# A change to a kernel

A Trainium2 kernel in Tile for eight cores. Each change is traced through the code before it is run; then its result is given, and at the end why.

## The inputs

From the reference program:

~~~python
D_MODEL = 1024
BATCH = 1
SEQ = 256
DEPTH = 2
D_MIX = D_MODEL
CONV_DIM = D_MIX // 4
CONV_K = 3
MLA_HEADS = 8
MLA_NOPE = 64
MLA_ROPE = 32
MLA_V = 64
MLA_Q_RANK = 384
MLA_KV_RANK = 256
LRU_DIM = D_MIX // 4
LRU_BLOCKS = 4
LRU_BW = LRU_DIM // LRU_BLOCKS
LRU_CONV_K = 4
LRU_C = 8.0
ROPE_THETA = 10000.0
Q_BLOCK = 128
D_FF = 3584
N_EXPERTS = 8
TOP_K = 2
N_DENSE = (DEPTH + 1) // 2
N_MOE = DEPTH // 2
DN_ALPHA = (2.0 * DEPTH) ** 0.25
DN_BETA = (8.0 * DEPTH) ** -0.25
LN_EPS = 1e-5
RMS_EPS = 1e-6
IN_SPLITS = (CONV_DIM, CONV_DIM, CONV_DIM, MLA_Q_RANK, MLA_KV_RANK, MLA_ROPE, LRU_DIM, LRU_DIM)
D_IN = sum(IN_SPLITS)
MIX_SPLITS = (CONV_DIM, MLA_HEADS * MLA_V, LRU_DIM)
kernel_name = "hymba_style_conv_mla_rglru_moe_encoder"
~~~

The reference program's inputs, by name, type and shape, before any split over the cores:

~~~text
x: bfloat16 [1, 256, 1024]
ln_in_g: bfloat16 [1024]
ln_in_b: bfloat16 [1024]
w_in: bfloat16 [2, 1024, 1952]
conv_w: bfloat16 [2, 3, 256]
q_norm_g: bfloat16 [2, 384]
w_uq: bfloat16 [2, 384, 768]
kv_norm_g: bfloat16 [2, 256]
w_ukv: bfloat16 [2, 256, 1024]
lru_conv_w: bfloat16 [2, 4, 256]
lru_conv_b: bfloat16 [2, 256]
lru_wa: bfloat16 [2, 2, 4, 64, 64]
lru_ba: bfloat16 [2, 2, 256]
lru_wi: bfloat16 [2, 2, 4, 64, 64]
lru_bi: bfloat16 [2, 2, 256]
lru_lam: bfloat16 [2, 2, 256]
mix_norm_g: bfloat16 [2, 1024]
w_out: bfloat16 [2, 1024, 1024]
ln1_g: bfloat16 [2, 1024]
ln1_b: bfloat16 [2, 1024]
dense_w_gate: bfloat16 [1, 1024, 3584]
dense_w_up: bfloat16 [1, 1024, 3584]
dense_w_down: bfloat16 [1, 3584, 1024]
moe_w_router: bfloat16 [1, 1024, 8]
moe_w_gate: bfloat16 [1, 8, 1024, 3584]
moe_w_up: bfloat16 [1, 8, 1024, 3584]
moe_w_down: bfloat16 [1, 8, 3584, 1024]
ln2_g: bfloat16 [2, 1024]
ln2_b: bfloat16 [2, 1024]
~~~

## The kernel

This version passes the check below. Parts that the changes do not touch are left out, as marked.

~~~python
import ml_dtypes
import numpy as np
from concourse import bass, mybir
F32 = mybir.dt.float32
F16 = mybir.dt.float16
BF16 = mybir.dt.bfloat16
I32 = mybir.dt.int32
ALU = mybir.AluOpType
AF = mybir.ActivationFunctionType
AX = mybir.AxisListType
GROUPS = [list(range(8))]
ALL8 = ("core_a", "core_b", "hbm")
ALPHA = float((2.0 * 2) ** 0.25)
SCALE = float(96 ** -0.5)
def input_shard_spec():
    return {
        "x": (None, ALL8, None),
        "conv_w": (None, None, ALL8),
        "w_uq": (None, None, ALL8),
        "w_ukv": (None, None, ALL8),
        "lru_wa": (None, None, ("core_a", "core_b"), None, "hbm"),
        "lru_wi": (None, None, ("core_a", "core_b"), None, "hbm"),
# ... lines 23 to 53 left out
def kernel(tc, ins, outs):
    nc = tc.nc
    V, S, G, T, Q = nc.vector, nc.scalar, nc.gpsimd, nc.tensor, nc.sync
# ... lines 57 to 64 left out
    def sync_dep(a, b):
        tc.add_manual_dep(
            a.ins, b.ins.name,
            mybir.DependencyInfo(mybir.DependencyClass.Sync, mybir.DependencyReason.DATA),
            reason="pacing",
        )
    from contextlib import ExitStack
    with ExitStack() as es:
        wp = es.enter_context(tc.sbuf_pool(name="wp", bufs=1))
        cp = es.enter_context(tc.sbuf_pool(name="cp", bufs=1))
        bk = es.enter_context(tc.sbuf_pool(name="bk", bufs=1))
        pp = es.enter_context(tc.psum_pool(name="pp", bufs=7))
        pw = es.enter_context(tc.psum_pool(name="pw", bufs=1))
        def ps(dt=F32, n=512):
            return pp.tile([128, n], dt, name="psb", tag="psb")
        mxs = ExitStack()
        wk = mxs.enter_context(tc.sbuf_pool(name="mx", bufs=1))
        def r128(ap):
            return ap.rearrange("(k c) -> k c", c=128)
        xin = cp.tile([32, 1024], BF16, name="xin")
        Q.dma_start(out=xin[:], in_=ins["x"][0])
        identb = cp.tile([128, 128], BF16, name="identb")
        Q.dma_start(out=identb[:], in_=bdr[:, :])
        cones = cp.tile([128, 128], F32, name="cones")
        S.dma_start(out=cones[:], in_=cdr[:, 0:128])
        pr0 = cp.tile([16, 128], BF16, name="pr0")
        S.dma_start(out=pr0[0:8, :], in_=r128(ins["ln_in_g"][:]))
        S.dma_start(out=pr0[8:16, :], in_=r128(ins["ln_in_b"][:]))
        identh = cp.tile([128, 128], F16, name="identh")
        cf = cp.tile([128, 512], F32, name="cf")
        rope = wk.tile([128, 512], F32, name="rope")
        ropeo = wk.tile([64, 32], F32, name="ropeo")
        pr = cp.tile([128, 128], BF16, name="pr")
        pr2 = cp.tile([48, 128], BF16, name="pr2")
        epsb = cp.tile([128, 3], F32, name="epsb")
# ... lines 100 to 103 left out
        state = {"gate": None}
        def gate(*insts):
            state["gate"] = insts
        def ld(out_ap, in_ap, q=None):
            d = (q or Q).dma_start(out=out_ap, in_=in_ap)
            for g_ in state["gate"] or ():
                sync_dep(d, g_)
            return d
        W = [dict() for _ in range(2)]
        def load_lat(l):
            win = ins["w_in"][l].rearrange("(k p) c -> p k c", p=128)
            W[l]["lat"] = []
            for i in range(2):
                t = wp.tile([128, 4, 704], BF16, name="lat%d_%d" % (l, i), tag="D%d" % (3 + i))
                ld(t[:, :, 0:672], win[:, 4 * i:4 * i + 4, 768:1440], Q)
                G.tensor_copy(t[:, :, 672:688], t[:, :, 656:672])
                G.tensor_copy(t[:, :, 688:704], t[:, :, 640:656])
                W[l]["lat"].append(t)
        def load_mixer(l, mid=None):
            w = W[l]
            win = ins["w_in"][l].rearrange("(k p) c -> p k c", p=128)
            z = w["z"] = wk.tile([128, 8, 224], BF16, name="z%d" % l)
# ... lines 126 to 129 left out
            uq_ = w["uq"] = wk.tile([128, 3, 128], BF16, name="uq%d" % l)
            ld(uq_[:, :, 0:96], ins["w_uq"][l].rearrange("(k p) c -> p k c", p=128))
            w["ukv"] = wk.tile([128, 2, 128], BF16, name="ukv%d" % l)
            ld(w["ukv"][:], ins["w_ukv"][l].rearrange("(k p) c -> p k c", p=128))
            hb = (pid % 2) * 32
            for nm in ("lru_wa", "lru_wi"):
                t = wk.tile([96, 2, 32], BF16, name=nm + str(l))
# ... lines 137 to 144 left out
        def load_wout(l, halves=(0, 1), mid=None):
            wo = ins["w_out"][l]
            W[l].setdefault("out", [])
            for i in halves:
                t = wp.tile([128, 4, 1024], BF16, name="wout%d_%d" % (l, i), tag="D%d" % (5 + i))
                W[l]["out"].append(t)
                if i == 0 and mid:
                    mid(t)
                    continue
                ld(t[0:64], wo[256 + 256 * i:512 + 256 * i].rearrange("(r p) d -> p r d", p=64))
                ld(t[64:96], wo[128 * i:128 * i + 128].rearrange("(r p) d -> p r d", p=32))
                ld(t[96:128], wo[768 + 128 * i:896 + 128 * i].rearrange("(r p) d -> p r d", p=32))
# ... lines 157 to 162 left out
        for j, nm in enumerate(("lru_ba", "lru_bi", "lru_lam")):
            G.dma_start(out=pr2[10 + 2 * j:12 + 2 * j, 0:64], in_=ins[nm][:, :, :].rearrange("l d c -> l (d c)"))
        G.dma_start(out=pr2[16:22, 64:96], in_=ins["conv_w"][:, :, :].rearrange("l k c -> (l k) c"))
        G.dma_start(out=pr2[32:38, :], in_=ins["q_norm_g"][:, :].rearrange("l (k c) -> (l k) c", c=128))
        G.dma_start(out=pr2[38:42, :], in_=ins["kv_norm_g"][:, :].rearrange("l (k c) -> (l k) c", c=128))
        def late_params():
            for i, nm in enumerate(("ln1_g", "ln1_b", "ln2_g", "ln2_b")):
                ld(pr[16 + 16 * i:32 + 16 * i, :], ins[nm][:, :].rearrange("l (k c) -> (l k) c", c=128))
            for l in range(2):
                mg = ins["mix_norm_g"][l]
                rows = pr[90 + 8 * l:98 + 8 * l, :]
                ld(rows[:, 0:64], mg[256:768].rearrange("(r c) -> r c", c=64))
                ld(rows[:, 64:96], mg[0:256].rearrange("(r c) -> r c", c=32))
                ld(rows[:, 96:128], mg[768:1024].rearrange("(r c) -> r c", c=32))
        def transpose_params():
            pt_ps = ps(BF16, 1024)
            T.transpose(pt_ps[0:128, 0:128], pr[:], identb[:])
            V.tensor_copy(pt[:], pt_ps[:, 0:128])
        wr = cp.tile([128, 8, 8], BF16, name="wr")
        qmask = cp.tile([128, 128], F32, name="qmask")
        gq = cp.tile([128, 256], BF16, name="gq")
        bq = cp.tile([128, 256], BF16, name="bq")
# ... lines 185 to 187 left out
        dg = wp.tile([128, 8, 448], BF16, name="dg", tag="D0")
        du = wp.tile([128, 8, 448], BF16, name="du", tag="D1")
        dd = wp.tile([112, 4, 1024], BF16, name="dd", tag="D2")
        mg_t, mu_t = {}, {}
        def load_ff(which, j, pool=None):
            ts, src, nm = ((mg_t, gsrc, "mg"), (mu_t, usrc, "mu"))[which]
            t = (pool or wp).tile([128, 8, 512], BF16, name="%s%d" % (nm, j))
            ts[j] = t
            for hf in range(2):
                ld(t[:, 4 * hf:4 * hf + 4, :], src[:, 4 * hf:4 * hf + 4, 512 * j:512 * j + 512])
        pt = cp.tile([128, 128], F32, name="pt")
        pt2 = cp.tile([128, 48], F32, name="pt2")
        pin = cp.tile([128, 16], F32, name="pin")
        x0 = wk.tile([128, 8, 32], F32, name="x0", tag="uu")
        def load_x0():
            xp_ = ps(BF16, 1024)
            for k in range(8):
                xi = T.transpose(xp_[:, 32 * k:32 * k + 32], xin[:, 128 * k:128 * k + 128], identb[0:32, 0:32])
            warm(3, xi)
            V.tensor_copy(x0[:].rearrange("p k t -> p (k t)"), xp_[:, 0:256])
        def load_pin(after):
            pp_ = ps(BF16, 1024)
            T.transpose(pp_[:, 0:16], pr0[:], identb[0:16, 0:16])
            order(S.copy(pin[:], pp_[:, 0:16]), after)
        def params(mm, dve):
            order(V.tensor_copy(pr2[0:10, 32:64], pr2[0:10, 0:32]), dve)
            pt_ps = ps(BF16, 1024)
            order(T.transpose(pt_ps[0:128, 0:48], pr2[:], identb[0:48, 0:48]), mm)
            V.tensor_copy(pt2[:], pt_ps[:, 0:48])
        LN_EPS, RMS_EPS, TINY = (epsb[:, i:i + 1] for i in range(3))
        table = {"ins": None}
        wps = pw.tile([128, 512], F32, name="wps")
        def warm(n, after=None):
            for _ in range(n):
                m = T.matmul(wps[:], identb[:], identb[:].unsqueeze(1).to_broadcast([128, 4, 128]), start=True, stop=True)
                if after is not None:
                    order(m, after)
                after = m
            return after
        def order(a, b):
            tc.add_manual_dep(
                a.ins, b.ins.name,
                mybir.DependencyInfo(mybir.DependencyClass.NoSync, mybir.DependencyReason.DATA),
                reason="activation table order",
            )
        def use_table(name, after=()):
            p = S.preload_act_table_set(name)
            for a in after:
                order(p, a)
            if table["ins"] is not None:
                order(p, table["ins"])
            table["ins"] = p
        def act(*a, **k):
            i = S.activation(*a, **k)
            if table["ins"] is not None:
                order(i, table["ins"])
            return i
        def power(dst, src, eps, p, scale=1.0):
            act(dst, src, AF.Ln, bias=eps, scale=scale)
            return act(dst, dst, AF.Exp, scale=p)
        LNT, TANHT = "natural_log_exp_and_others", "exp_and_others"
        use_table(LNT)
        ones_d = cones[:]
        ones1, gmask, iota, tri = (cf[:, 128 * i:128 * i + 128] for i in range(4))
        cosT, sinT = rope[64:96, 0:256], rope[64:96, 256:512]
        coso, sino = ropeo[0:32, :], ropeo[32:64, :]
        sp = cp.tile([64, 8], F32, name="sp")
        def decay_rates():
            lam = pt2[0:64, 14:16]
            nl, e, w1, d1, ln, mk = (cp.tile([64, 2], F32, name="sp%d" % i) for i in range(6))
            S.activation(nl[:], lam, AF.Abs)
            act(e[:], nl[:], AF.Exp, scale=-1.0)
            V.tensor_scalar(out=w1[:], in0=e[:], scalar1=1.0, scalar2=None, op0=ALU.add)
            V.tensor_scalar(out=d1[:], in0=w1[:], scalar1=1.0, scalar2=None, op0=ALU.subtract)
            V.tensor_scalar(out=mk[:], in0=d1[:], scalar1=0.0, scalar2=None, op0=ALU.is_equal)
            last = act(ln[:], w1[:], AF.Ln)
            V.tensor_add(ln[:], ln[:], mk[:])
            V.tensor_add(d1[:], d1[:], mk[:])
            V.reciprocal(d1[:], d1[:])
            V.tensor_mul(ln[:], ln[:], d1[:])
            V.tensor_mul(ln[:], ln[:], e[:])
            V.tensor_scalar(out=nl[:], in0=lam, scalar1=-1.0, scalar2=0.0, op0=ALU.mult, op1=ALU.max)
            V.tensor_add(ln[:], ln[:], nl[:])
            V.tensor_scalar(out=sp[:, 0:2], in0=ln[:], scalar1=2.0, scalar2=None, op0=ALU.mult)
            V.tensor_scalar(out=sp[:, 6:8], in0=ln[:], scalar1=-4.0, scalar2=None, op0=ALU.mult)
            V.tensor_scalar(out=sp[:, 2:6], in0=pt2[0:64, 10:14], scalar1=0.5, scalar2=None, op0=ALU.mult)
            return last
        xall = cp.tile([128, 8, 256], F16, name="xall", tag="ex0")
        lall = wk.tile([128, 8, 384], F16, name="lall")
        yall = wk.tile([128, 8, 32], F32, name="yall")
        def xchg(dst, src, stream, **kw):
            with tc.collective(replica_groups=GROUPS, shared_outs=[dst[:]], sems=1, stream=stream) as cc:
                inc = cc.remote_dma_broadcast_einops(dst[:], src[:], remote_sem=cc.sems[0], **kw)
                cc.wait_inc(cc.sems[0], inc, acquire=[dst[:]])
        def bc(ap, shape, axis):
            return ap.unsqueeze(axis).to_broadcast(shape)
        def layer_norm(r, g, b, nm, then=None, planes=None, mid=None, hot=0):
            st = bk.tile([128, 2, 32], F32, name="ln_st")
            sq = bk.tile([128, 8, 32], F32, name="ln_sq")
            sqi = S.activation(sq[:], r[:], AF.Square)
            if mid:
                mid(sqi)
            V.tensor_reduce(out=st[:, 0, :], in_=r[:].rearrange("p k t -> p t k"), axis=AX.X, op=ALU.add)
            V.tensor_reduce(out=st[:, 1, :], in_=sq[:].rearrange("p k t -> p t k"), axis=AX.X, op=ALU.add)
            p_ = ps()
            warm(hot, T.matmul(p_[:, 0:64], ones_d, st[:].rearrange("p a t -> p (a t)"), start=True, stop=True))
            m2 = bk.tile([128, 2, 32], F32, name="ln_m2")
            S.activation(m2[:, 0], p_[:, 0:32], AF.Square)
            V.tensor_tensor(m2[:, 1], p_[:, 32:64], m2[:, 0], ALU.subtract)
            rs = bk.tile([128, 32], F32, name="ln_rs")
            last = power(rs[:], m2[:, 1], LN_EPS, -0.5)
            if then:
                use_table(then, [last])
            c = bk.tile([128, 8, 32], F32, name="ln_c")
            sh = [128, 8, 32]
            V.tensor_tensor(c[:], r[:], bc(p_[:, 0:32], sh, 1), ALU.subtract)
            V.tensor_tensor(c[:], c[:], bc(g, sh, 2), ALU.mult)
            V.tensor_tensor(c[:], c[:], bc(rs[:], sh, 1), ALU.mult)
            xh = bk.tile([128, 8, 32], F16, name="xh", bufs=2)
            state["ln"] = V.tensor_tensor(xh[:], c[:], bc(b, sh, 2), ALU.add)
            if planes is None:
                xo = bk.tile([128, 8, 32], F32, name="x_" + nm, tag="xres", bufs=2)
                G.tensor_tensor(xo[:], c[:], bc(b, sh, 2), ALU.add)
                return xo, xh
            xo = bk.tile([128, 8, 32], F32, name="x_" + nm, tag="xres", bufs=2)
            V.tensor_tensor(xo[:], c[:], bc(b, sh, 2), ALU.add)
            return xo, xh
        def mixer(l, x, xh, after_x, after_l, after_y, pre=None):
            w = W[l]
            xchg(xall, xh[:].rearrange("p k t -> p (k t)"), "x", repeat="R p f -> S p R f")
            xl = wk.tile([128, 8, 32], F16, name="xl")
            gate(state["ln"])
            after_x()
            xli = V.tensor_sub(xl[:], x[:], xh[:])
            lp = ps()
            for b in range(6):
                m = 128 if b < 5 else 64
                n = 0
                for pl in (xh, xl):
                    for k in range(8):
                        li = T.matmul(lp[0:m, 32 * b:32 * b + 32], w["lat"][k // 4][:, k % 4, 128 * b:128 * b + m], pl[:, k, :], start=(n == 0), stop=(n == 15))
# ... lines 329 to 331 left out
            st = wk.tile([128, 2, 32], F32, name="lat_st")
            sq = wk.tile([128, 5, 32], F32, name="lat_sq", tag="uu")
            lpv = lp[:, 0:192].rearrange("p (b t) -> p b t", b=6)
            S.activation(sq[:, 0:3], lpv[:, 0:3], AF.Square, scale=float((1024 / 384) ** 0.5))
            S.activation(sq[:, 3:5], lpv[:, 3:5], AF.Square, scale=2.0)
            V.tensor_reduce(out=st[:, 0, :], in_=sq[:, 0:3].rearrange("p k t -> p t k"), axis=AX.X, op=ALU.add)
# ... lines 338 to 340 left out
            rs = wk.tile([128, 2, 32], F32, name="lat_rs")
# ... lines 342 to 345 left out
            ln_ = wk.tile([128, 6, 32], F32, name="lat_n", tag="rt")
            sh = [128, 3, 32]
            V.tensor_tensor(ln_[:, 0:3], lpv[:, 0:3], bc(pt2[:, 32 + 3 * l:35 + 3 * l], sh, 2), ALU.mult)
            sh2 = [128, 2, 32]
            V.tensor_tensor(ln_[:, 3:5], lpv[:, 3:5], bc(pt2[:, 38 + 2 * l:40 + 2 * l], sh2, 2), ALU.mult)
            V.memset(ln_[:, 5, :], 0.0)
            kr = wk.tile([32, 2, 32], F32, name="kr")
            V.tensor_tensor(kr[:, 0], lp[0:32, 160:192], coso, ALU.mult)
            V.tensor_tensor(kr[:, 1], lp[32:64, 160:192], sino, ALU.mult)
            V.tensor_add(ln_[0:32, 5], kr[:, 0], kr[:, 1])
            V.tensor_tensor(ln_[:, 0:3], ln_[:, 0:3], bc(rs[:, 0], sh, 1), ALU.mult)
            V.tensor_tensor(ln_[:, 3:5], ln_[:, 3:5], bc(rs[:, 1], sh2, 1), ALU.mult)
            lw = wk.tile([128, 2, 6, 32], F16, name="lw")
            V.tensor_copy(lw[:, 0], ln_[:])
# ... lines 360 to 367 left out
            for k in range(8):
                zi = T.matmul(zA[:, 0:256], w["z"][:, k, 0:128], xall[:, :, 32 * k:32 * k + 32], start=(k == 0), stop=(k == 7))
            warm(5, zi)
            Y = wk.tile([128, 256], F32, name="Y")
            t1, t2, t3, t4, t5, t6 = (wk.tile([128, 260], F32, name="mt%d" % i) for i in range(6))
            xp = wk.tile([96, 260], F32, name="xp")
            V.memset(xp[:, 0:1], 0.0)
            V.memset(xp[:, 257:260], 0.0)
            S.copy(xp[:, 1:257], zB[0:96, 0:256])
            xc = wk.tile([96, 256], F32, name="xc")
            xc16 = wk.tile([96, 256], F16, name="xc16")
            V.tensor_scalar(out=xc[:], in0=xp[:, 0:256], scalar1=pt2[0:96, 4 * l:4 * l + 1], scalar2=pt2[0:96, 8 + l:9 + l], op0=ALU.mult, op1=ALU.add)
            for k in range(1, 4):
                V.scalar_tensor_tensor(out=xc[:], in0=xp[:, k:k + 256], scalar=pt2[0:96, 4 * l + k:4 * l + k + 1], in1=xc[:], op0=ALU.mult, op1=ALU.add)
            S.copy(xc16[:], xc[:])
            gp = ps()
            T.matmul(gp[0:64, 0:256], w["lru_wa"][:].rearrange("p d c -> p (d c)"), xc16[:], start=True, stop=True)
            T.matmul(gp[0:64, 256:512], w["lru_wi"][:].rearrange("p d c -> p (d c)"), xc16[:], start=True, stop=True)
            ta, ti, sv, aa, sq2 = (t[0:64, 0:256] for t in (t1, t2, t3, t5, t6))
            uu = wk.tile([64, 256], F32, name="uu", tag="uu")
            th = [act(ta, gp[0:64, 0:256], AF.Tanh, scale=0.5, bias=sp[:, 2 + l:3 + l])]
            th += [act(sv, ta, AF.Tanh, scale=sp[:, l:l + 1], bias=sp[:, l:l + 1])]
            th += [act(ti, gp[0:64, 256:512], AF.Tanh, scale=0.5, bias=sp[:, 4 + l:5 + l])]
            th += [act(aa, ta, AF.Exp, scale=sp[:, 6 + l:7 + l], bias=sp[:, 6 + l:7 + l])]
            gl, gs, gt = t1[:, 0:256], t2[:, 0:256], t3[:, 0:256]
            r_ = slice(96, 128)
            S.mul(gl[r_, :], zA[r_, 0:256], 0.25)
            S.activation(gs[r_, :], zA[r_, 0:256], AF.Square)
            V.tensor_scalar(out=gs[r_, :], in0=gs[r_, :], scalar1=0.044715, scalar2=1.0, op0=ALU.mult, op1=ALU.add)
            V.tensor_tensor(gs[r_, :], gs[r_, :], gl[r_, :], ALU.mult)
            th += [act(gt[r_, :], gs[r_, :], AF.Tanh, scale=4 * 0.7978845608028654)]
            V.scalar_tensor_tensor(out=uu[:], in0=ti, scalar=1.0, in1=xc[0:64, :], op0=ALU.add, op1=ALU.mult)
            V.scalar_tensor_tensor(out=uu[:], in0=aa, scalar=1.0, in1=uu[:], op0=ALU.add, op1=ALU.mult)
            V.scalar_tensor_tensor(out=gl[r_, :], in0=gt[r_, :], scalar=1.0, in1=gl[r_, :], op0=ALU.add, op1=ALU.mult)
            A, B, cb, tc_ = t1, t2[:, 0:256], t3[:, 0:256], t4[:, 0:256]
            V.memset(A[64:96, 0:1], 0.0)
            V.memset(A[64:96, 257:260], 0.0)
            S.copy(B[64:96, :], zA[32:64, 0:256])
            V.tensor_tensor(A[64:96, 1:257], zA[64:96, 0:256], B[64:96, :], ALU.mult)
            S.copy(cb[64:96, :], zA[0:32, 0:256])
            cw = pt2[64:96, 16 + 3 * l:19 + 3 * l]
            V.tensor_scalar(out=tc_[64:96, :], in0=A[64:96, 0:256], scalar1=cw[:, 0:1], scalar2=None, op0=ALU.mult)
            for k in range(1, 3):
                V.scalar_tensor_tensor(out=tc_[64:96, :], in0=A[64:96, k:k + 256], scalar=cw[:, k:k + 1], in1=tc_[64:96, :], op0=ALU.mult, op1=ALU.add)
            G.tensor_tensor(Y[64:96, :], tc_[64:96, :], cb[64:96, :], ALU.mult)
            kps, qps, sws, vps = ps(), ps(), ps(), ps()
            n = 0
            for pl in range(2):
# ... lines 416 to 418 left out
            for pl in range(2):
                T.matmul(kps[64:96, 0:256], identh[0:32, 0:32], lv[0:32, :, pl, 5, :], start=(pl == 0), stop=(pl == 1))
            n = 0
            for pl in range(2):
# ... lines 423 to 430 left out
            kvc = wk.tile([128, 2, 8, 32], F16, name="kvc")
# ... lines 432 to 436 left out
            use_table(LNT, th)
            pw_ = power(sq2, sv, TINY[0:64], 0.5)
            Kt = wk.tile([96, 256], F32, name="Kt", tag="Kt")
            Qt = wk.tile([96, 256], F32, name="Qt")
            rt = wk.tile([96, 256], F32, name="rt", tag="rt")
# ... lines 442 to 446 left out
            vs = wk.tile([128, 2, 64], F16, name="vs")
# ... lines 448 to 451 left out
            mx = wk.tile([128, 2], F32, name="mx")
            sm = wk.tile([128, 2], F32, name="sm")
            dgm = wk.tile([128, 2, 128], F16, name="dgm")
            P = [wk.tile([128, 256], F16, name="P%d" % b) for b in range(2)]
# ... lines 456 to 470 left out
            PT = [wk.tile([128, 256], F16, name="PT%d" % b) for b in range(2)]
# ... lines 472 to 486 left out
            ysq = wk.tile([128, 8, 32], F32, name="ysq", tag="rt")
            yg = wk.tile([128, 8, 32], F32, name="yg", tag="Kt")
            V.tensor_mul(ysq[:], yall[:], yall[:])
            gate(yi, yl)
            after_y()
            G.tensor_tensor(yg[:], yall[:], bc(pt[:, 90 + 8 * l:98 + 8 * l], [128, 8, 32], 2), ALU.mult)
            ys = wk.tile([128, 32], F32, name="ys")
            V.tensor_reduce(out=ys[:], in_=ysq[:].rearrange("p k t -> p t k"), axis=AX.X, op=ALU.add)
            p_ = ps()
            T.matmul(p_[:, 0:32], gmask, ys[:], start=True, stop=True)
            yv = wk.tile([128, 32], F32, name="yv")
            power(yv[:], p_[:, 0:32], RMS_EPS, -0.5)
            yn = wk.tile([128, 8, 32], F16, name="yn")
            V.tensor_tensor(yn[:], yg[:], bc(yv[:], [128, 8, 32], 1), ALU.mult)
            op = ps()
            for b in range(8):
                for r in range(8):
                    T.matmul(op[:, 32 * b:32 * b + 32], w["out"][r // 4][:, r % 4, 128 * b:128 * b + 128], yn[:, r, :], start=(r == 0), stop=(r == 7))
            res = bk.tile([128, 8, 32], F32, name="res")
            V.scalar_tensor_tensor(out=res[:].rearrange("p k t -> p (k t)"), in0=x[:].rearrange("p k t -> p (k t)"), scalar=ALPHA, in1=op[:, 0:256], op0=ALU.mult, op1=ALU.add)
            return layer_norm(res, pt[:, 16 + 8 * l:24 + 8 * l], pt[:, 32 + 8 * l:40 + 8 * l], "a%d" % l, then=TANHT, planes=l or None, hot=6 if l else 14)
        def reduce_scatter(pt16, x):
            fall = cp.tile([128, 8, 256], F16, name="fall", tag="ex1")
            with tc.collective(replica_groups=GROUPS, shared_outs=[fall[:]], sems=1, stream="f") as cc:
                inc = cc.remote_dma_broadcast_einops(
                    fall[:].rearrange("p r (b t) -> p r b t", b=8), pt16[:], remote_sem=cc.sems[0], rearrange="R p b (S t) -> S p R b t")
                cc.wait_inc(cc.sems[0], inc, acquire=[fall[:]])
            p_ = ps()
            for r in range(8):
                fs = T.matmul(p_[:, 0:256], identh[:], fall[:, r, :], start=(r == 0), stop=(r == 7))
            warm(5, fs)
            res = bk.tile([128, 8, 32], F32, name="res")
            V.scalar_tensor_tensor(out=res[:].rearrange("p k t -> p (k t)"), in0=x[:].rearrange("p k t -> p (k t)"), scalar=ALPHA, in1=p_[:, 0:256], op0=ALU.mult, op1=ALU.add)
            return res
        def silu_mul(dst, g, u, tmp):
            i = act(tmp, g, AF.Tanh, scale=0.5)
            V.scalar_tensor_tensor(out=tmp, in0=tmp, scalar=1.0, in1=g, op0=ALU.add, op1=ALU.mult)
            V.scalar_tensor_tensor(out=dst, in0=tmp, scalar=0.5, in1=u, op0=ALU.mult, op1=ALU.mult)
            return i
        md = {}
        def load_down(i):
            md[i] = wp.tile([128, 4, 1024], BF16, name="md%d" % i, tag="D%d" % i)
            ld(md[i][:], dsrc[:, 4 * i:4 * i + 4, :])
        load_x0()
        x, xh = layer_norm(x0, pin[:, 0:8], pin[:, 8:16], "in", planes=1, mid=load_pin, hot=6)
        half = []
        wo0 = ins["w_out"][0]
        load_mixer(0, lambda: gate(state["ln"]))
        def load_pieces(*ps_):
            for which, j, hf in ps_:
                ts, src, nm = ((mg_t, gsrc, "mg"), (mu_t, usrc, "mu"))[which]
                if j not in ts:
                    ts[j] = wp.tile([128, 8, 512], BF16, name="%s%d" % (nm, j))
                ld(ts[j][:, 4 * hf:4 * hf + 4, :], src[:, 4 * hf:4 * hf + 4, 512 * j:512 * j + 512])
        def seg0x():
            ld(identh[:], hdr[:, :])
            ld(rope[64:96, :], cdr[64:96, 640:1152])
            load_wout(0, (0,), half.append)
            ld(half[0][0:64], wo0[256:512].rearrange("(r p) d -> p r d", p=64))
            ld(half[0][64:96], wo0[0:128].rearrange("(r p) d -> p r d", p=32))
        def seg0l():
            ld(cf[:, 0:256], cdr[:, 128:384])
            ld(half[0][96:128], wo0[768:896].rearrange("(r p) d -> p r d", p=32))
            load_wout(0, (1,))
            late_params()
            ld(dg[:], ins["dense_w_gate"][0].rearrange("(k p) c -> p k c", p=128))
        def seg0y():
            ld(du[:], ins["dense_w_up"][0].rearrange("(k p) c -> p k c", p=128))
            ld(dd[:], ins["dense_w_down"][0].rearrange("(k p) c -> p k c", p=112))
            load_lat(1)
        def segE():
            load_mixer(1)
            load_wout(1)
            ld(cf[:, 256:512], cdr[:, 384:640])
            ld(wr[:], ins["moe_w_router"][0].rearrange("(k p) e -> p k e", p=128))
            ld(qmask[:], cdr[:, 1152:1280])
            for t, nm in ((gq, "ln2_g"), (bq, "ln2_b")):
                ld(t[:], ins[nm][1].rearrange("(q c) -> q c", q=4).unsqueeze(0).to_broadcast([32, 4, 256]))
        def segF():
            load_pieces((0, 0, 0), (0, 0, 1), (1, 0, 0), (1, 0, 1))
        def seg1x():
            load_pieces((0, 1, 0), (0, 1, 1), (1, 1, 0))
        def seg1l():
            load_pieces((1, 1, 1), (0, 2, 0), (0, 2, 1), (1, 2, 0), (1, 2, 1), (0, 3, 0), (0, 3, 1))
        def seg1y():
            load_pieces((1, 3, 0), (1, 3, 1), (0, 4, 0), (0, 4, 1), (1, 4, 0), (1, 4, 1))
        x, xh = mixer(0, x, xh, seg0x, seg0l, seg0y, decay_rates)
        xchg(xall, xh[:].rearrange("p k t -> p (k t)"), "x", repeat="R p f -> S p R f")
        gate(state["ln"])
        segE()
        hT = bk.tile([112, 4, 256], F16, name="hT", tag="xt")
        for c in range(4):
# ... lines 579 to 582 left out
            tmp = bk.tile([128, 256], F32, name="ftmp", tag="ftmp", bufs=2)
            last = silu_mul(hT[:, c], gu[0:112, 0:256], gu[0:112, 256:512], tmp[0:112])
        use_table(LNT, [last])
        part = bk.tile([128, 8, 256], F16, name="part")
        for b2 in range(4):
            dp = ps()
            for i in range(2):
                b = 2 * b2 + i
                for c in range(4):
                    di = T.matmul(dp[:, 256 * i:256 * i + 256], dd[:, c, 128 * b:128 * b + 128], hT[:, c], start=(c == 0), stop=(c == 3))
            fi = (V.tensor_copy if b2 % 2 else S.copy)(part[:, 2 * b2:2 * b2 + 2].rearrange("p a t -> p (a t)"), dp[:])
        warm(10, di)
        gate(fi)
        segF()
        x, xh = layer_norm(reduce_scatter(part, x), pt[:, 48:56], pt[:, 64:72], "b0", planes=1, hot=6)
        x, xh = mixer(1, x, xh, seg1x, seg1l, seg1y)
        mxs.close()
        wk = lk = es.enter_context(tc.sbuf_pool(name="lk", bufs=1, reuse_waits="tile"))
        wrf = cp.tile([128, 8, 8], F32, name="wrf")
        G.tensor_copy(wrf[:], wr[:])
        rp = ps()
        for k in range(8):
            T.matmul(rp[0:32, 0:8], x[:, k, :], wrf[:, k, :], start=(k == 0), stop=(k == 7))
        tp = [ps(F16, 1024) for _ in range(2)]
        for k in range(8):
            T.transpose(tp[k // 4][0:32, 128 * (k % 4):128 * (k % 4) + 128], xh[:, k, :], identh[:])
        xt = bk.tile([32, 1024], F16, name="xt", tag="xt")
        S.copy(xt[:, 0:512], tp[0][0:32, 0:512])
        m8 = wk.tile([32, 8], F32, name="m8")
        V.max(m8[:], rp[0:32, 0:8])
        nm1 = wk.tile([32, 2], F32, name="nm1")
        V.tensor_scalar(out=nm1[:, 0:1], in0=m8[:, 0:1], scalar1=-1.0, scalar2=None, op0=ALU.mult)
        ee = wk.tile([32, 16], F32, name="ee")
        act(ee[:, 0:8], rp[0:32, 0:8], AF.Exp, bias=nm1[:, 0:1])
        gates = wk.tile([32, 8], F32, name="gates")
        V.scalar_tensor_tensor(out=ee[:, 8:16], in0=rp[0:32, 0:8], scalar=m8[:, 1:2], in1=ee[:, 0:8], op0=ALU.is_ge, op1=ALU.mult, accum_out=nm1[:, 1:2])
        V.reciprocal(nm1[:, 1:2], nm1[:, 1:2])
        gi = V.tensor_scalar(out=gates[:], in0=ee[:, 8:16], scalar1=nm1[:, 1:2], scalar2=None, op0=ALU.mult)
        order(V.tensor_copy(xt[:, 512:1024], tp[1][0:32, 0:512]), gi)
        C = cp.tile([128, 2], F32, name="C")
        xchg(C, gates, "g", rearrange="R (a h) S -> S (R a) h", sizes=dict(h=2))
        xg = cp.tile([128, 2, 1024], F16, name="xg", tag="ex0")
        xchg(xg, xt, "x", repeat="R (a h) c -> S (R a) h c", sizes=dict(h=2))
        gate(gi)
        xq = cp.tile([128, 256], F16, name="xq")
        ld(xq[:], xt[:].rearrange("t (q c) -> t q c", q=4))
        for j in (5, 6):
            load_ff(0, j, lk)
            load_ff(1, j, lk)
        for i in range(7):
            load_down(i)
        M = wk.tile([128, 2], F32, name="M")
        V.tensor_scalar(out=M[:], in0=C[:], scalar1=0.0, scalar2=None, op0=ALU.is_gt)
        sp_ = ps()
        T.matmul(sp_[:, 0:2], tri, M[:], start=True, stop=True)
        T.matmul(sp_[:, 2:4], ones1, M[:], start=True, stop=True)
        slot = wk.tile([128, 8], F32, name="slot")
        V.tensor_copy(slot[:, 4:8], sp_[:, 0:4])
        V.tensor_add(slot[:, 0:1], slot[:, 4:5], slot[:, 5:6])
        V.tensor_add(slot[:, 1:2], slot[:, 0:1], M[:, 0:1])
        cnt = wk.tile([128, 2], I32, name="cnt")
        V.tensor_scalar(out=slot[:, 6:7], in0=slot[:, 6:7], scalar1=slot[:, 7:8], scalar2=-73.0, op0=ALU.add, op1=ALU.add)
        V.tensor_scalar(out=cnt[:, 0:1], in0=slot[:, 6:7], scalar1=0.0, scalar2=63.0, op0=ALU.max, op1=ALU.min)
        V.tensor_scalar(out=cnt[:, 1:2], in0=cnt[:, 0:1], scalar1=3, scalar2=None, op0=ALU.arith_shift_right)
        V.tensor_scalar(out=slot[:, 2:4], in0=slot[:, 0:2], scalar1=128.0, scalar2=None, op0=ALU.subtract)
        pout = bk.tile([128, 2, 1024], F16, name="pout", tag="part")
        s01 = wk.tile([128, 2, 128], F16, name="s01")
        sg = wk.tile([128, 2, 128], F16, name="sg")
        xe = wk.tile([128, 8, 128], F16, name="xe")
        GT = wk.tile([128, 2, 128], F16, name="GT")
# ... lines 653 to 669 left out
        fe = bk.tile([128, 1024], F16, name="fe", tag="xt")
        def scatter(o, d):
            S.copy(fe[:, o:o + 512], d[:])
            for h in range(2):
                dp = ps()
                T.matmul(dp[:], GT[:, h], fe[:, o:o + 512], start=True, stop=True)
                dst = pout[:, h, o:o + 512]
                V.tensor_add(dst, dst, dp[:])
        hts = (cp.tile([128, 16, 128], F16, name="hta", tag="ex1"), wk.tile([128, 12, 128], F16, name="htb"))
        def experts(n):
            for j2 in range(14):
# ... lines 681 to 686 left out
                tmp = bk.tile([128, 256], F32, name="ftmp", tag="ftmp", bufs=2)
# ... lines 688 to 691 left out
            dt_ = [bk.tile([128, 4, 128], F16, name="dt%d" % i, tag=t) for i, t in enumerate(("ln_sq", "ln_c"))]
            def down(i, b):
                for j in range(4 * i, 4 * i + 4):
                    T.matmul(acc[b // 2][:, 128 * (b % 2):128 * (b % 2) + n], md[i][:, j % 4, 128 * b:128 * b + 128], hts[j // 16][:, j % 16, 0:n], start=(j == 0 and b % 2 == 0), stop=(j == 27 and b % 2 == 1))
            def to_rows(g):
                tps = ps(F16, 1024)
                for b in (2 * g, 2 * g + 1):
                    T.transpose(tps[0:n, 128 * (b % 2):128 * (b % 2) + 128], dt_[g // 2][:, b % 4, 0:n], identh[:])
                (V.tensor_copy if g % 2 else S.copy)(fe[0:n, 256 * g:256 * g + 256], tps[0:n, 0:256])
            def to_tokens(g):
                for h in range(2):
                    dp = ps()
                    T.matmul(dp[:, 0:256], GT[0:n, h], fe[0:n, 256 * g:256 * g + 256], start=True, stop=True)
                    (V.tensor_copy if h else S.copy)(pout[:, h, 256 * g:256 * g + 256], dp[:, 0:256])
# ... lines 706 to 717 left out
        def overflow():
            route(2)
            d0, d1 = ps(), ps()
            hs = bk.tile([128, 512], F16, name="hs", tag="ln_sq")
            hT2 = bk.tile([128, 4, 128], F16, name="hT2", tag="ln_c")
            for j in range(7):
# ... lines 724 to 727 left out
                for hf in range(2):
                    tmp = bk.tile([128, 256], F32, name="ftmp", tag="ftmp", bufs=2)
                    silu_mul(hs[:, 256 * hf:256 * hf + 256], g_[:, 256 * hf:256 * hf + 256], u_[:, 256 * hf:256 * hf + 256], tmp[:])
                htp = ps(F16, 1024)
                for i in range(4):
                    T.transpose(htp[:, 128 * i:128 * i + 128], hs[:, 128 * i:128 * i + 128], identh[:])
                V.tensor_copy(hT2[:].rearrange("p a s -> p (a s)"), htp[:, 0:512])
                for o, d in ((0, d0), (512, d1)):
# ... lines 736 to 746 left out
        fall = cp.tile([128, 8, 256], F16, name="fall2", tag="ex1")
        xchg(fall, pout, "f", rearrange="R (S a) h (q c) -> S (a h q) R c", sizes=dict(q=4))
        st2 = wk.tile([128, 8], F32, name="st2")
        use_table(LNT, [S.copy(st2[:, 6:7], pout[:, 0, 0:1])])
        p_ = ps()
        for r in range(8):
            T.matmul(p_[:, 0:256], identh[:], fall[:, r, :], start=(r == 0), stop=(r == 7))
        rq = bk.tile([128, 256], F32, name="res")
        V.scalar_tensor_tensor(out=rq[:], in0=xq[:], scalar=ALPHA, in1=p_[:, 0:256], op0=ALU.mult, op1=ALU.add, accum_out=st2[:, 0:1])
        sqq = bk.tile([128, 256], F32, name="ln_sq")
        act(sqq[:], rq[:], AF.Square, accum_out=st2[:, 1:2])
        mp, mp2 = ps(), ps()
        T.matmul(mp[:, 0:1], qmask[:], st2[:, 0:1], start=True, stop=True)
        T.matmul(mp2[:, 0:1], qmask[:], st2[:, 1:2], start=True, stop=True)
        V.tensor_copy(st2[:, 2:3], mp[:, 0:1])
        V.tensor_scalar(out=st2[:, 3:4], in0=st2[:, 2:3], scalar1=st2[:, 2:3], scalar2=-1.0, op0=ALU.mult, op1=ALU.mult)
        V.tensor_scalar(out=st2[:, 4:5], in0=st2[:, 3:4], scalar1=1e-5, scalar2=None, op0=ALU.add)
        yq = bk.tile([128, 256], F32, name="ln_c")
        V.scalar_tensor_tensor(out=yq[:], in0=rq[:], scalar=st2[:, 2:3], in1=gq[:], op0=ALU.subtract, op1=ALU.mult)
        power(st2[:, 5:6], mp2[:, 0:1], st2[:, 4:5], -0.5)
        ob = bk.tile([128, 256], BF16, name="ob", tag="xt")
        V.scalar_tensor_tensor(out=ob[:], in0=yq[:], scalar=st2[:, 5:6], in1=bq[:], op0=ALU.mult, op1=ALU.add)
        of = bk.tile([128, 8, 256], BF16, name="of", tag="part")
        xchg(of, ob, "o", repeat="R p c -> S p R c")
        Q.dma_start(out=out[0].rearrange("(r t) (q c) -> (t q) r c", r=8, q=4), in_=of[:])
~~~

## The check

Each version is built for the chip and then run in the instruction-level simulator with its race detector on. The run must end, and the outputs must be finite and agree with the reference within bounds. A version can fail by a data race, a semaphore race, a deadlock, NaN or inf, wrong values, a read of memory that it has not written, or a refusal by the build. The simulator fills memory that was never written with NaN and refuses most reads of bytes that still belong to an earlier tile. Tile gives a tile its slot at its first write; tiles of one tag take their slots in the order in which the code first writes them, while other ready work may be reordered; a deadlock over slots is found when the kernel is built.

## Change 1, to the kernel above

~~~diff
--- before.py
+++ after.py
@@ -199,6 +199,8 @@
         pt2 = cp.tile([128, 48], F32, name="pt2")
         pin = cp.tile([128, 16], F32, name="pin")
         x0 = wk.tile([128, 8, 32], F32, name="x0", tag="uu")
+        dgc = wk.tile([96, 8, 96], F16, name="dgc")
+        dgs = wk.tile([96, 6, 32], F16, name="dgs")
         def load_x0():
             xp_ = ps(BF16, 1024)
             for k in range(8):
@@ -214,6 +216,11 @@
             pt_ps = ps(BF16, 1024)
             order(T.transpose(pt_ps[0:128, 0:48], pr2[:], identb[0:48, 0:48]), mm)
             V.tensor_copy(pt2[:], pt_ps[:, 0:48])
+            for l in range(2):
+                for k in range(4):
+                    G.tensor_scalar(out=dgc[:, 4 * l + k], in0=identb[0:96, 0:96], scalar1=pt2[0:96, 4 * l + k:4 * l + k + 1], scalar2=None, op0=ALU.mult)
+                for k in range(3):
+                    G.tensor_scalar(out=dgs[64:96, 3 * l + k], in0=identb[64:96, 64:96], scalar1=pt2[64:96, 16 + 3 * l + k:17 + 3 * l + k], scalar2=None, op0=ALU.mult)
         LN_EPS, RMS_EPS, TINY = (epsb[:, i:i + 1] for i in range(3))
         table = {"ins": None}
         wps = pw.tile([128, 512], F32, name="wps")
@@ -281,7 +288,7 @@
                 cc.wait_inc(cc.sems[0], inc, acquire=[dst[:]])
         def bc(ap, shape, axis):
             return ap.unsqueeze(axis).to_broadcast(shape)
-        def layer_norm(r, g, b, nm, then=None, planes=None, mid=None, hot=0):
+        def layer_norm(r, g, b, nm, then=None, planes=None, mid=None, hot=0, router=False):
             st = bk.tile([128, 2, 32], F32, name="ln_st")
             sq = bk.tile([128, 8, 32], F32, name="ln_sq")
             sqi = S.activation(sq[:], r[:], AF.Square)
@@ -290,21 +297,34 @@
             V.tensor_reduce(out=st[:, 0, :], in_=r[:].rearrange("p k t -> p t k"), axis=AX.X, op=ALU.add)
             V.tensor_reduce(out=st[:, 1, :], in_=sq[:].rearrange("p k t -> p t k"), axis=AX.X, op=ALU.add)
             p_ = ps()
-            warm(hot, T.matmul(p_[:, 0:64], ones_d, st[:].rearrange("p a t -> p (a t)"), start=True, stop=True))
-            m2 = bk.tile([128, 2, 32], F32, name="ln_m2")
-            S.activation(m2[:, 0], p_[:, 0:32], AF.Square)
-            V.tensor_tensor(m2[:, 1], p_[:, 32:64], m2[:, 0], ALU.subtract)
-            rs = bk.tile([128, 32], F32, name="ln_rs")
-            last = power(rs[:], m2[:, 1], LN_EPS, -0.5)
+            n = 32
+            if router:
+                n = 33
+                state["rp"] = rp = ps()
+                for k in range(8):
+                    T.matmul(rp[0:32, 0:8], r[:, k, :], wgc[:, k, :], start=(k == 0), stop=(k == 7))
+                for i in range(2):
+                    T.matmul(p_[:, 33 * i:33 * i + 32], ones_d, st[:, i], start=True, stop=True)
+                    T.matmul(p_[:, 33 * i + 32:33 * i + 33], st[:, i].unsqueeze(1).to_broadcast([128, 4, 32]), cones[:, 0:1], start=True, stop=True)
+            else:
+                warm(hot, T.matmul(p_[:, 0:64], ones_d, st[:].rearrange("p a t -> p (a t)"), start=True, stop=True))
+            m2 = bk.tile([128, 2, 33], F32, name="ln_m2")
+            S.activation(m2[:, 0, 0:n], p_[:, 0:n], AF.Square)
+            V.tensor_tensor(m2[:, 1, 0:n], p_[:, n:2 * n], m2[:, 0, 0:n], ALU.subtract)
+            rs = bk.tile([128, 33], F32, name="ln_rs")
+            state["rs"] = rs
+            last = power(rs[:, 0:n], m2[:, 1, 0:n], LN_EPS, -0.5)
             if then:
                 use_table(then, [last])
             c = bk.tile([128, 8, 32], F32, name="ln_c")
             sh = [128, 8, 32]
             V.tensor_tensor(c[:], r[:], bc(p_[:, 0:32], sh, 1), ALU.subtract)
             V.tensor_tensor(c[:], c[:], bc(g, sh, 2), ALU.mult)
-            V.tensor_tensor(c[:], c[:], bc(rs[:], sh, 1), ALU.mult)
+            V.tensor_tensor(c[:], c[:], bc(rs[:, 0:32], sh, 1), ALU.mult)
             xh = bk.tile([128, 8, 32], F16, name="xh", bufs=2)
             state["ln"] = V.tensor_tensor(xh[:], c[:], bc(b, sh, 2), ALU.add)
+            if router:
+                return None, xh
             if planes is None:
                 xo = bk.tile([128, 8, 32], F32, name="x_" + nm, tag="xres", bufs=2)
                 G.tensor_tensor(xo[:], c[:], bc(b, sh, 2), ALU.add)
@@ -369,17 +389,17 @@
                 zi = T.matmul(zA[:, 0:256], w["z"][:, k, 0:128], xall[:, :, 32 * k:32 * k + 32], start=(k == 0), stop=(k == 7))
             warm(5, zi)
             Y = wk.tile([128, 256], F32, name="Y")
-            t1, t2, t3, t4, t5, t6 = (wk.tile([128, 260], F32, name="mt%d" % i) for i in range(6))
-            xp = wk.tile([96, 260], F32, name="xp")
+            t1, t2, t3, t5, t6 = (wk.tile([128, 256], F32, name="mt%d" % i) for i in range(5))
+            A = wk.tile([96, 260], F16, name="A")
+            xp = wk.tile([96, 260], F16, name="xp")
             V.memset(xp[:, 0:1], 0.0)
             V.memset(xp[:, 257:260], 0.0)
             S.copy(xp[:, 1:257], zB[0:96, 0:256])
-            xc = wk.tile([96, 256], F32, name="xc")
             xc16 = wk.tile([96, 256], F16, name="xc16")
-            V.tensor_scalar(out=xc[:], in0=xp[:, 0:256], scalar1=pt2[0:96, 4 * l:4 * l + 1], scalar2=pt2[0:96, 8 + l:9 + l], op0=ALU.mult, op1=ALU.add)
-            for k in range(1, 4):
-                V.scalar_tensor_tensor(out=xc[:], in0=xp[:, k:k + 256], scalar=pt2[0:96, 4 * l + k:4 * l + k + 1], in1=xc[:], op0=ALU.mult, op1=ALU.add)
-            S.copy(xc16[:], xc[:])
+            xcp = ps()
+            for k in range(4):
+                T.matmul(xcp[0:96, 0:256], dgc[:, 4 * l + k], xp[:, k:k + 256], start=(k == 0), stop=(k == 3))
+            S.activation(xc16[:], xcp[0:96, 0:256], AF.Identity, bias=pt2[0:96, 8 + l:9 + l])
             gp = ps()
             T.matmul(gp[0:64, 0:256], w["lru_wa"][:].rearrange("p d c -> p (d c)"), xc16[:], start=True, stop=True)
             T.matmul(gp[0:64, 256:512], w["lru_wi"][:].rearrange("p d c -> p (d c)"), xc16[:], start=True, stop=True)
@@ -396,20 +416,19 @@
             V.tensor_scalar(out=gs[r_, :], in0=gs[r_, :], scalar1=0.044715, scalar2=1.0, op0=ALU.mult, op1=ALU.add)
             V.tensor_tensor(gs[r_, :], gs[r_, :], gl[r_, :], ALU.mult)
             th += [act(gt[r_, :], gs[r_, :], AF.Tanh, scale=4 * 0.7978845608028654)]
-            V.scalar_tensor_tensor(out=uu[:], in0=ti, scalar=1.0, in1=xc[0:64, :], op0=ALU.add, op1=ALU.mult)
+            V.scalar_tensor_tensor(out=uu[:], in0=ti, scalar=1.0, in1=xc16[0:64, :], op0=ALU.add, op1=ALU.mult)
             V.scalar_tensor_tensor(out=uu[:], in0=aa, scalar=1.0, in1=uu[:], op0=ALU.add, op1=ALU.mult)
             V.scalar_tensor_tensor(out=gl[r_, :], in0=gt[r_, :], scalar=1.0, in1=gl[r_, :], op0=ALU.add, op1=ALU.mult)
-            A, B, cb, tc_ = t1, t2[:, 0:256], t3[:, 0:256], t4[:, 0:256]
+            B, cb = t2[:, 0:256], t3[:, 0:256]
             V.memset(A[64:96, 0:1], 0.0)
             V.memset(A[64:96, 257:260], 0.0)
             S.copy(B[64:96, :], zA[32:64, 0:256])
             V.tensor_tensor(A[64:96, 1:257], zA[64:96, 0:256], B[64:96, :], ALU.mult)
             S.copy(cb[64:96, :], zA[0:32, 0:256])
-            cw = pt2[64:96, 16 + 3 * l:19 + 3 * l]
-            V.tensor_scalar(out=tc_[64:96, :], in0=A[64:96, 0:256], scalar1=cw[:, 0:1], scalar2=None, op0=ALU.mult)
-            for k in range(1, 3):
-                V.scalar_tensor_tensor(out=tc_[64:96, :], in0=A[64:96, k:k + 256], scalar=cw[:, k:k + 1], in1=tc_[64:96, :], op0=ALU.mult, op1=ALU.add)
-            G.tensor_tensor(Y[64:96, :], tc_[64:96, :], cb[64:96, :], ALU.mult)
+            acp = ps()
+            for k in range(3):
+                T.matmul(acp[64:96, 0:256], dgs[64:96, 3 * l + k], A[64:96, k:k + 256], start=(k == 0), stop=(k == 2))
+            V.tensor_tensor(Y[64:96, :], acp[64:96, 0:256], cb[64:96, :], ALU.mult)
             kps, qps, sws, vps = ps(), ps(), ps(), ps()
             n = 0
             for pl in range(2):
@@ -504,7 +523,7 @@
                     T.matmul(op[:, 32 * b:32 * b + 32], w["out"][r // 4][:, r % 4, 128 * b:128 * b + 128], yn[:, r, :], start=(r == 0), stop=(r == 7))
             res = bk.tile([128, 8, 32], F32, name="res")
             V.scalar_tensor_tensor(out=res[:].rearrange("p k t -> p (k t)"), in0=x[:].rearrange("p k t -> p (k t)"), scalar=ALPHA, in1=op[:, 0:256], op0=ALU.mult, op1=ALU.add)
-            return layer_norm(res, pt[:, 16 + 8 * l:24 + 8 * l], pt[:, 32 + 8 * l:40 + 8 * l], "a%d" % l, then=TANHT, planes=l or None, hot=6 if l else 14)
+            return layer_norm(res, pt[:, 16 + 8 * l:24 + 8 * l], pt[:, 32 + 8 * l:40 + 8 * l], "a%d" % l, then=TANHT, hot=14, router=bool(l))
         def reduce_scatter(pt16, x):
             fall = cp.tile([128, 8, 256], F16, name="fall", tag="ex1")
             with tc.collective(replica_groups=GROUPS, shared_outs=[fall[:]], sems=1, stream="f") as cc:
@@ -550,6 +569,7 @@
             load_wout(0, (1,))
             late_params()
             ld(dg[:], ins["dense_w_gate"][0].rearrange("(k p) c -> p k c", p=128))
+            load_pieces((0, 0, 0), (0, 0, 1))
         def seg0y():
             ld(du[:], ins["dense_w_up"][0].rearrange("(k p) c -> p k c", p=128))
             ld(dd[:], ins["dense_w_down"][0].rearrange("(k p) c -> p k c", p=112))
@@ -562,14 +582,17 @@
             ld(qmask[:], cdr[:, 1152:1280])
             for t, nm in ((gq, "ln2_g"), (bq, "ln2_b")):
                 ld(t[:], ins[nm][1].rearrange("(q c) -> q c", q=4).unsqueeze(0).to_broadcast([32, 4, 256]))
+            load_pieces((1, 0, 0), (1, 0, 1))
         def segF():
-            load_pieces((0, 0, 0), (0, 0, 1), (1, 0, 0), (1, 0, 1))
+            load_pieces((0, 1, 0), (0, 1, 1), (1, 1, 0), (1, 1, 1))
         def seg1x():
-            load_pieces((0, 1, 0), (0, 1, 1), (1, 1, 0))
+            load_pieces((0, 2, 0), (0, 2, 1), (1, 2, 0))
         def seg1l():
-            load_pieces((1, 1, 1), (0, 2, 0), (0, 2, 1), (1, 2, 0), (1, 2, 1), (0, 3, 0), (0, 3, 1))
+            load_pieces((1, 2, 1), (0, 3, 0), (0, 3, 1), (1, 3, 0), (1, 3, 1), (0, 4, 0), (0, 4, 1))
         def seg1y():
-            load_pieces((1, 3, 0), (1, 3, 1), (0, 4, 0), (0, 4, 1), (1, 4, 0), (1, 4, 1))
+            load_pieces((1, 4, 0), (1, 4, 1))
+            for i in range(3):
+                load_down(i)
         x, xh = mixer(0, x, xh, seg0x, seg0l, seg0y, decay_rates)
         xchg(xall, xh[:].rearrange("p k t -> p (k t)"), "x", repeat="R p f -> S p R f")
         gate(state["ln"])
@@ -594,31 +617,42 @@
         warm(10, di)
         gate(fi)
         segF()
+        wrf, wgc = (bk.tile([128, 8, 8], F32, name=n) for n in ("wrf", "wgc"))
+        sh88 = [128, 8, 8]
+        G.tensor_tensor(wgc[:], wr[:], bc(pt[:, 24:32], sh88, 2), ALU.mult)
+        G.tensor_tensor(wrf[:], wr[:], bc(pt[:, 40:48], sh88, 2), ALU.mult)
+        rw = ps()
+        for k in range(8):
+            T.matmul(rw[:, 0:8], ones_d, wgc[:, k], start=(k == 0), stop=(k == 7))
+        s2 = bk.tile([128, 16], F32, name="s2")
+        V.tensor_copy(s2[:, 8:16], rw[:, 0:8])
+        rw = ps()
+        for k in range(8):
+            T.matmul(rw[:, 0:8], ones1, wrf[:, k], start=(k == 0), stop=(k == 7))
+        V.tensor_copy(s2[:, 0:8], rw[:, 0:8])
+        G.tensor_tensor(wgc[:], wgc[:], bc(s2[:, 8:16], sh88, 1), ALU.subtract)
         x, xh = layer_norm(reduce_scatter(part, x), pt[:, 48:56], pt[:, 64:72], "b0", planes=1, hot=6)
         x, xh = mixer(1, x, xh, seg1x, seg1l, seg1y)
         mxs.close()
         wk = lk = es.enter_context(tc.sbuf_pool(name="lk", bufs=1, reuse_waits="tile"))
-        wrf = cp.tile([128, 8, 8], F32, name="wrf")
-        G.tensor_copy(wrf[:], wr[:])
-        rp = ps()
-        for k in range(8):
-            T.matmul(rp[0:32, 0:8], x[:, k, :], wrf[:, k, :], start=(k == 0), stop=(k == 7))
+        lg = wk.tile([32, 8], F32, name="lg")
+        V.scalar_tensor_tensor(out=lg[:], in0=state["rp"][0:32, 0:8], scalar=state["rs"][0:32, 32:33], in1=s2[0:32, 0:8], op0=ALU.mult, op1=ALU.add)
         tp = [ps(F16, 1024) for _ in range(2)]
         for k in range(8):
             T.transpose(tp[k // 4][0:32, 128 * (k % 4):128 * (k % 4) + 128], xh[:, k, :], identh[:])
         xt = bk.tile([32, 1024], F16, name="xt", tag="xt")
         S.copy(xt[:, 0:512], tp[0][0:32, 0:512])
         m8 = wk.tile([32, 8], F32, name="m8")
-        V.max(m8[:], rp[0:32, 0:8])
+        V.max(m8[:], lg[:])
         nm1 = wk.tile([32, 2], F32, name="nm1")
         V.tensor_scalar(out=nm1[:, 0:1], in0=m8[:, 0:1], scalar1=-1.0, scalar2=None, op0=ALU.mult)
         ee = wk.tile([32, 16], F32, name="ee")
-        act(ee[:, 0:8], rp[0:32, 0:8], AF.Exp, bias=nm1[:, 0:1])
+        act(ee[:, 0:8], lg[:], AF.Exp, bias=nm1[:, 0:1])
         gates = wk.tile([32, 8], F32, name="gates")
-        V.scalar_tensor_tensor(out=ee[:, 8:16], in0=rp[0:32, 0:8], scalar=m8[:, 1:2], in1=ee[:, 0:8], op0=ALU.is_ge, op1=ALU.mult, accum_out=nm1[:, 1:2])
+        V.scalar_tensor_tensor(out=ee[:, 8:16], in0=lg[:], scalar=m8[:, 1:2], in1=ee[:, 0:8], op0=ALU.is_ge, op1=ALU.mult, accum_out=nm1[:, 1:2])
         V.reciprocal(nm1[:, 1:2], nm1[:, 1:2])
         gi = V.tensor_scalar(out=gates[:], in0=ee[:, 8:16], scalar1=nm1[:, 1:2], scalar2=None, op0=ALU.mult)
-        order(V.tensor_copy(xt[:, 512:1024], tp[1][0:32, 0:512]), gi)
+        V.tensor_copy(xt[:, 512:1024], tp[1][0:32, 0:512])
         C = cp.tile([128, 2], F32, name="C")
         xchg(C, gates, "g", rearrange="R (a h) S -> S (R a) h", sizes=dict(h=2))
         xg = cp.tile([128, 2, 1024], F16, name="xg", tag="ex0")
@@ -629,7 +663,7 @@
         for j in (5, 6):
             load_ff(0, j, lk)
             load_ff(1, j, lk)
-        for i in range(7):
+        for i in range(3, 7):
             load_down(i)
         M = wk.tile([128, 2], F32, name="M")
         V.tensor_scalar(out=M[:], in0=C[:], scalar1=0.0, scalar2=None, op0=ALU.is_gt)
@@ -747,6 +781,8 @@
         fall = cp.tile([128, 8, 256], F16, name="fall2", tag="ex1")
         xchg(fall, pout, "f", rearrange="R (S a) h (q c) -> S (a h q) R c", sizes=dict(q=4))
         st2 = wk.tile([128, 8], F32, name="st2")
+        for _ in range(8):
+            T.matmul(wps[:], identh[:], pout[:, 1, 512:1024], start=True, stop=True)
         use_table(LNT, [S.copy(st2[:, 6:7], pout[:, 0, 0:1])])
         p_ = ps()
         for r in range(8):
~~~

### Trace

1. The diff, hunk by hunk.
- Pool `wk`: new `dgc` [96,8,96] F16 and `dgs` [96,6,32] F16.
- `params`: 8 + 6 GpSimd `tensor_scalar` writes into them from `identb` and `pt2`.
- `layer_norm`: new `router` flag, `m2` and `rs` 33 wide, new PSUM tile `rp`, extra columns in `p_`, early return of `None, xh`.
- `mixer`: convolutions move to TensorE (`xcp`, `acp`); `xp` and a new `A` are F16; `xc`, `t4`, `tc_` go; t-tiles are 256 wide.
- The call in `mixer` passes `router=bool(l)`.
- Segments: `mg`/`mu` loads come one index earlier; `load_down(0..2)` moves into `seg1y`.
- Before `reduce_scatter`: `wrf`, `wgc`, `s2` in `bk`, and two `rw` PSUM tiles. After mixer 1, `lg` replaces the old `rp`; one `order` goes.
- Tail: 8 matmuls into `wps` reading `pout[:, 1, 512:1024]`.

2. Are `dgc` and `dgs` written before they are read? The call of `params` is in left-out lines. The printed `ln_[:, 0:3]` line reads `pt2[:, 32 + 3 * l:35 + 3 * l]` before the convolutions, and only `params` prints a write of `pt2`. The same function then fills `dgc` indices 0..7 and `dgs` indices 0..5 for both layers, so layer 1 needs no second call. `dgs` is written on partitions 64:96 only, and read as `dgs[64:96, 3 * l + k]`. All operands are SBUF, legal for GpSimd.

3. A diagonal matmul mixes partitions, and 0 times NaN is NaN. Can a column of `pt2[0:96, 0:8]` hold an unwritten partition? The loads of those rows are partly left out. The old code already fed all 96 partitions of `xc` through `lru_wa` with K=96, so a NaN there would have reached every output of `gp` in the passing version. The values are finite.

4. LRU convolution by hand. `xp` columns: 0 zero, 1..256 data, 257..259 zero. k=0 reads 0..255, k=1 reads 1..256, k=3 reads 3..258; all are written. `dgc[:, 4 * l + k]` is K=96, M=96, F16 against F16, into `xcp[0:96, 0:256]`, 1 KiB of one bank. One group runs k=0 start to k=3 stop, alone in its tile. The bias comes in `AF.Identity` with `pt2[0:96, 8 + l:9 + l]`, the same column as before. Does Identity need another table? The Trainium skill's ScalarE page puts identity among the filler functions of every set, so the active table serves it.

5. Short convolution. `A[64:96]` has column 0 and 257..259 zeroed and 1..256 written from `zA` times `B`, one PSUM input. k=0 reads 0..255, k=2 reads 2..257. The matmul has K=32 from partition 64 and output at PSUM 64:96; the tile position (64,64) matches the operands' starts. `Y[64:96]` then moves from GpSimd to VectorE because `acp` is in PSUM; VectorE may read it, and `cb` is SBUF on the same quadrant. Legal.

6. `t1` was aliased as `A` up to column 260; now `A` is separate, and `t1`'s printed slices are 0:256, so the narrower tile holds them. Printed uses of `t4`, `tc_` and `xc` are all replaced: `uu` takes `xc16[0:64, :]`. Left-out lines of `mixer` are not guessed at. The numeric change is F16 rounding of `xp`, `A` and `xc16`, with fp32 sums. `xall`, which feeds `zA`, is already F16, so the added error is of the same size.

7. PSUM slots: `pp` has 7. `zA`, `zB`, `xcp`, `gp`, `acp`, `kps`, `qps`, `sws`, `vps` are nine. Could TensorE wait for ever? `zB`'s printed read is the copy to `xp`, done before `xcp`; `xcp` is freed by the activation to `xc16`, which `gp` needs; `gp` is freed by ACT Tanh reads; `zA`'s last printed read precedes `acp`. None of these readers waits for a later tile, so enough slots free up. No cycle.

8. Router statistics. n=33: i=0 writes `p_` 0:32 and 32:33; i=1 writes 33:65 and 65:66. `m2` reads 0:33 and 33:66, all written. The stationary `st[:, i].unsqueeze(1).to_broadcast([128, 4, 32])` has 128 columns, column q being token q%32; with `cones[:, 0:1]` the output is [128,1]. Every column of `cones` must be the mean weight, as `ones_d` gives means on every partition. So `rs[0:32, 32:33]` is the per-token rstd. Do four start=True matmuls in one bank harm each other? `first_mm` clears bits, not data, says the PSUM page, and none accumulates afterwards; `rp` has its own bank. With n=32 the other path keeps columns 0:32 and 32:64.

9. Router algebra. `wgc` = wr·g, with g in `pt[:, 24:32]`: `pr` rows 16..31 are ln1_g, layer 1 at 24. `pt[:, 40:48]` is ln1_b of layer 1. `ones_d` gives the mean over 1024 rows, subtracted in place; r·(wg − mean) equals (r − mean r)·wg. `ones1` gives the sum of b·w in `s2[:, 0:8]`. `lg` = rp·rstd + s2, the old logits. `ones1` is loaded by `cf[:, 0:256]` in `seg0l`, `wr` in `segE`; both precede. In-place `wgc` is a tracked write after the `rw` matmuls' read.

10. Lifetimes after `mxs.close()`: `rp` is PSUM, `rs`, `s2`, `wgc` are in `bk`, none in the closed pool, and no later `layer_norm` reuses `ln_rs`. `x` becomes None; its printed use in the router matmul is gone, and the residual uses `xq` from `xt`.

11. Weights. Pieces for j=0..4: gate 0 in `seg0l`, up 0 in `segE`, pair 1 in `segF`, 2 in `seg1x`/`seg1l`, 3 in `seg1l`, 4 in `seg1l`/`seg1y`; every half appears once. `load_down(0..2)` takes D0, D1, D2 after `dg`, `du`, `dd`, whose last reads are in the dense layer before mixer 1. D3..D6 stay late, after `lat1` and `wout1`. No slot cycle. `wr` precedes `segF`'s gated loads on the queue, so `wgc` cannot wait on `fi`.

12. Tail matmuls: `pout` is sent whole by `xchg`, so the read bytes are written. `of` reuses tag "part"; its first write follows release of `pout`, which includes these readers. `wps` is never read.

13. Space: `mx` gains 1920 + 520 bytes and loses 1040 + 80 + 520 + 1024; `bk` grows by well under 1 KiB and `cp` drops `wrf`. The growth is small.

14. No fault emerges. The riskiest new access is the read of `state["rs"][0:32, 32:33]` with `rp` after the mixer pool closes; the matmul into `p_[:, 33 * i + 32:33 * i + 33]` and the `bk` tile close it. The residual doubt is F16 precision at the top-2 choice and the broadcast stationary operand. The forecast is a pass.

Verdict before the run: it passes the check (chance of passing: 77 in 100).

### Result

The version was refused by the build.

~~~text
AssertionError: matmul: the stationary operand (lhsT) lowers to [[64, 128], [0, 4], [1, 32]], which must be a [K, M] pattern with exactly one free dimension (got 3 dims including the partition dim); slice or rearrange lhsT so its free dims merge (the compiler back end: "RHS AP can only have one free dimension")
~~~

## Trying a fix

The build reports a stationary operand of [[64, 128], [0, 4], [1, 32]]: partition step 64, which is the row of `st` ([128, 2, 32]), then a step of 0 taken 4 times, then 32 tokens. Change 1 brings it in with `st[:, i].unsqueeze(1).to_broadcast([128, 4, 32])` as second argument of the matmul into column `33 * i + 32` of `p_`. A step of 0 cannot merge with the tokens, so two free dimensions remain where lhsT may have one. `warm` broadcasts its moving operand, and every other printed lhsT has one free dimension. The repair must still write that column on all 128 partitions, because `m2` and `power` read it there; `st[:, i]` alone would fill only 0:32. Four copies in SBUF supply a real 128-column operand. They fit the 1 KiB `ln_c` slot, so `bk` does not grow.

~~~diff
--- before.py
+++ after.py
@@ -302,9 +302,11 @@
                 n = 33
                 state["rp"] = rp = ps()
+                st4 = bk.tile([128, 2, 128], F32, name="st4", tag="ln_c")
                 for k in range(8):
                     T.matmul(rp[0:32, 0:8], r[:, k, :], wgc[:, k, :], start=(k == 0), stop=(k == 7))
                 for i in range(2):
                     T.matmul(p_[:, 33 * i:33 * i + 32], ones_d, st[:, i], start=True, stop=True)
-                    T.matmul(p_[:, 33 * i + 32:33 * i + 33], st[:, i].unsqueeze(1).to_broadcast([128, 4, 32]), cones[:, 0:1], start=True, stop=True)
+                    V.tensor_copy(st4[:, i].rearrange("p (q t) -> p q t", q=4), bc(st[:, i], [128, 4, 32], 1))
+                    T.matmul(p_[:, 33 * i + 32:33 * i + 33], st4[:, i], cones[:, 0:1], start=True, stop=True)
             else:
                 warm(hot, T.matmul(p_[:, 0:64], ones_d, st[:].rearrange("p a t -> p (a t)"), start=True, stop=True))
~~~

`st4[:, i]` is 128 contiguous fp32 columns, one free dimension, and column q holds token q%32 as intended. The later `c` shares tag `ln_c`; its first write waits for the two matmuls that read `st4`, and these wait for nothing from `c`, so no slot cycle forms. The remaining risk lies in what the refusal hid: the SBUF total, F16 rounding at the top-2 choice, and slot order of the earlier loads. None of these shows a definite fault, so a pass is more likely. Chance of passing: 72 in 100.

The patched version passed the check.

The run confirms that a copied `st4` with one free dimension is accepted, and that the SBUF total, the slot order and the F16 rounding named as risks stay within this check; the patched version was not run on a chip. The patch cures the fault. It keeps the rest of change 1 and adds only two VectorE copies before the narrow matmuls, and a shared `ln_c` slot in which `c` waits for `st4`'s readers.

## Why change 1 failed

The rule comes from the message: `lhsT` must be a [K, M] pattern with exactly one free dimension. The two free dimensions here could merge only if the outer step equalled the inner step times the inner count, here 1 × 32, and a broadcast step is 0. Before the change `layer_norm` had no such operand: its statistics matmul kept `ones_d` stationary and passed `st` as the moving operand.

On a chip. The build refuses this version, so no program exists and nothing reaches a chip.

The trace in hindsight. Step 8 is wrong. It took `st[:, i].unsqueeze(1).to_broadcast([128, 4, 32])`, counted "128 columns", and tested the values and the PSUM flags, but never whether a stationary operand may have two free dimensions. Step 14 named "the broadcast stationary operand" as a residual doubt and still forecast a pass. The other doubt there, F16 precision at the top-2 choice, did not show in the run of the patched version.

The passing kernel's `warm` does broadcast, `identb[:].unsqueeze(1).to_broadcast([128, 4, 128])`, but as the third argument, the moving operand. Its printed stationary operands are whole tiles or plain slices, or are merged first, as in `w["lru_wa"][:].rearrange("p d c -> p (d c)")`. That contrast could be read before the run.

To carry over. When a change gives a `matmul` without a DoubleRow `perf_mode` a new `lhsT` that is sliced, rearranged or broadcast, write out its [step, count] list: the build accepts exactly one free dimension there after merging, so free dimensions that do not merge are refused. A step-0 dimension beside the real one is such a case, although the moving operand in the passing `warm` has that form.
